# A change to a kernel

A Trainium2 kernel in raw Bass. Each change is traced through the code before it is run; then its result is given, and at the end why.

## The inputs

From the reference program:

~~~python
D_MODEL = 1024
BATCH = 1
SEQ = 1024
DEPTH = 1
CONV_W = D_MODEL // 2
N_HEADS = 8
HEAD_DIM = (D_MODEL - CONV_W) // N_HEADS
ATTN_W = N_HEADS * HEAD_DIM
IN_COLS = 3 * CONV_W + 3 * ATTN_W
CONV_K = 3
D_FF = 2816
PLE_DIM = 256
DILATED_PAIRS = ((128, 1), (512, 4), (2048, 16))
BLOCK = 128
EPS = 1e-6
CHUNK = 64
Q_BLOCK = 128
HEAD_DIM_2 = 64
MIX_WIDTH = D_MODEL
A_WIDTH = MIX_WIDTH // 2
B_WIDTH = MIX_WIDTH - A_WIDTH
A_HEADS = A_WIDTH // HEAD_DIM_2
B_HEADS = B_WIDTH // HEAD_DIM_2
KV_LATENT = 128
IDX_HEADS = 4
IDX_DIM = 32
TOPK_MAX = 256
NUM_BUCKETS = 32
MAX_DISTANCE = 128
ROPE_BASE = 10000.0
RMS_EPS = 1e-6
GN_EPS = 1e-5
FFN_HIDDEN = ((-(-(8 * D_MODEL) // 3) + 255) // 256) * 256
IN_SIZES = [A_WIDTH, KV_LATENT, IDX_HEADS * IDX_DIM, IDX_DIM, IDX_HEADS,
            B_WIDTH, B_WIDTH, B_WIDTH, B_WIDTH]
IN_WIDTH = sum(IN_SIZES)
IN_OFFSETS = [int(o) for o in np.cumsum(IN_SIZES)[:-1]]
_drawn_inputs = setup_inputs
def setup_inputs(seed=0):
    out = dict(first_inputs(seed))
    for name, value in second_inputs(seed + 1).items():
        if name != "x":
            out[name + "_2"] = value
    return out
def setup_inputs(seed=0):
    import zlib
    import numpy as np
    out = dict(_drawn_inputs(seed))
    spreads = {}
    factors = {'conv_b': 8.0,
     'ffn_conv_b': 8.0,
     'g_ple': 7.038,
     'norm1_w_2': 4.484,
     'q_norm_w_2': 8.0,
     'k_norm_w_2': 8.0,
     'kv_norm_w_2': 8.0,
     'rel_bias_2': 8.0,
     'ret_gn_w_2': 8.0,
     'ret_gn_b_2': 8.0,
     'norm2_w_2': 5.919}
    for name, (base, spread) in spreads.items():
        noise = np.random.default_rng([zlib.crc32(name.encode()), seed]).standard_normal(out[name].shape)
        drawn = base * np.exp(spread * noise) if base else spread * noise
        out[name] = __import__('jax').numpy.asarray(drawn.astype(out[name].dtype))
    for name, factor in factors.items():
        out[name] = (out[name] * factor).astype(out[name].dtype)
    return out
~~~

## The kernel

This version passes the check below. Parts that the changes do not touch are left out, as marked.

~~~python
import concourse.bass as bass
from concourse import mybir
ALU = mybir.AluOpType
ACT = mybir.ActivationFunctionType
F32 = mybir.dt.float32
# ... lines 6 to 11 stand in the diff
GROUPS = [(0, 2), (2, 6), (6, 10), (10, 14), (14, 18), (18, 22)]
NF = 22
COLS = [("g_mix", 8), ("g_ffn", 8), ("g_ple", 8), ("norm1_w_2", 8), ("norm2_w_2", 8),
        ("conv_w", 12), ("conv_b", 4), ("ffn_conv_w", 66), ("ffn_conv_b", 22),
# ... lines 16 to 34 left out
class Plan:
    def __init__(self, nc):
        self.nc, self.sems, self.book, self.held = nc, {}, {}, {}
        for name in ("w_hi", "w_lo", "sq", "add", "std", "rstd", "ntmp", "h_hi", "h_lo", "hn_a", "hn_v", "evict",
                     "gate", "mul", "resid", "att_max", "att_exp", "att_pt", "att_ptv", "att_rec", "att_out", "mask", "bias",
# ... lines 40 to 62 left out
    def up(self, sem, *key, also=None):
        s = self.sems[sem]
        s.n = self.held[sem[1]] if sem[0] == "free" else s.n + s.step
        for name in (key, also):
            assert name is None or self.book.setdefault(name, (sem, s.n)) == (sem, s.n), name
        return s.handle, s.step
    def at(self, *key):
        sem, n = self.book.get(key, ("w_hi", 1)) if self.counting else self.book[key]
        if sem[0] == "full":
            self.held[sem[1]] = n
        return self.sems[sem].handle, n
# ... lines 74 to 84 left out
class Weave:
# ... lines 86 to 89 left out
    def tick(self):
        if self.line:
            try:
                next(self.line[0])
            except StopIteration:
                self.line.pop(0)
    def drain(self):
        while self.line:
            self.tick()
def walk(nk, pace, slots, tick, piece=None):
    for kk in range(nk):
# ... lines 101 to 104 left out
        if kk in slots:
# ... lines 106 to 152 left out
ATT2 = [(h, i) for i in range(8) for h in range(8)]
SOFF = {}
_at = 0
for _i in range(2, 8):
    SOFF[_i] = _at
# ... lines 158 to 200 left out
def memory(k):
    nc = k.nc
    size = {F32: 4, F32R: 4, I32: 4}
    def put(name, shape, at, dt=F32):
        n = size[dt]
        for s in shape[1:]:
            n *= s
        return nc.alloc_sbuf_tensor_at(name, shape, dt, offset=at), (at + n + 31) // 32 * 32
    at = 16512
    k.Hh, at = put("Hh", [128, 8, T], at, F32R)
    k.Hl, at = put("Hl", [128, 8, T], at, F32R)
    k.Wr, at = put("Wr", [128, 3, 1024], at)
    k.Wh, at = put("Wh", [128, 3, 1024], at, F32R)
    k.Wl, at = put("Wl", [128, 3, 1024], at, F32R)
    k.acc, at = put("acc", [128, T], at)
    k.rr, at = put("rr", [128, T], at)
    k.K1, at = put("K1", [128, 4, 512], at)
    k.cols, at = put("cols", [128, NCOL], at)
    k.mats, at = put("mats", [128, NMAT], at)
    k.sml, at = put("sml", [128, 512], at)
    base = at
    k.PS = nc.alloc_psum_tensor("PS", [128, 4096], F32)
    k.KT, at = put("KT", [128, 4, T], base)
    k.X1, _ = put("X1", [128, 8, T], at)
    k.QT, at = put("QT", [128, 4, T], at)
    k.Vt, at = put("Vt", [128, 8, 512], at)
    k.PP, _ = put("PP", [128, 3, T], at)
    k.HS, _ = put("HS", [128, 6, 512], at)
    at += 12 * T
    k.PT, at = put("PT", [128, 2, T], at)
    k.KSa = [put(f"KSa{z}", [128, T], base + 4 * T * z, F32R)[0] for z in range(2)]
    k.KSr, _ = put("KSr", [128, T], base + 8 * T)
    k.QHa, _ = put("QHa", [128, T], base + 12 * T, F32R)
    k.QLa, _ = put("QLa", [128, T], base + 28 * T, F32R)
    k.QLr, _ = put("QLr", [128, T], base + 28 * T)
    k.YX, at = put("YX", [128, T], at)
    k.YC, at = put("YC", [128, 2, T], at)
    k.ZC, at = put("ZC", [128, T + 2], at)
    k.mn, at = put("mn", [128, 64], at)
    k.sx, at = put("sx", [128, 64], at)
    k.rx, at = put("rx", [128, 64], at)
    k.TN, at = put("TN", [128, 512], at)
    k.X2, at = put("X2", [128, 8, T], base)
    k.T3, _ = put("T3", [128, 4, 2, 512], base, F32R)
    k.T4, _ = put("T4", [128, 4, 2, 512], base + 16 * T, F32R)
    k.T2, _ = put("T2", [128, 4, 2, 512], at, F32R)
    k.G1, at = put("G1", [128, 4, T], at)
    home = at
    k.RW, at = put("RW", [128, 2, 2, T], at)
    k.SW, at = put("SW", [128, 3, 512], at)
    k.GB, at = put("GB", [128, 2, T], at)
    k.TU, at = put("TU", [128, 2, 512], at)
    k.T12, _ = put("T12", [128, 3, 2, 512], at - 12 * T, F32R)
    k.T12b, _ = put("T12b", [128, 2, 512], 16512 + 64 * T + 36 * T + 12 * T, F32R)
    ring = 16512 + 64 * T
    k.RG, _ = put("RG", [128, 9, 2, 512], ring, F32R)
    k.SG = (nc.alloc_sbuf_tensor_at("SG0", [128, T + 2], F32, offset=ring + 36 * T + 4 * T),
            nc.alloc_sbuf_tensor_at("SG1", [128, T + 2], F32, offset=at))
    k.VW, _ = put("VW", [128, 3, 512], ring + 36 * T + 10 * T)
    k.R2, _ = put("R2", [128, 3, 2, 512], ring)
    k.G0h, _ = put("G0h", [128, 8, T], 16512)
    k.G0l, _ = put("G0l", [128, 8, T], 16512 + 32 * T)
    k.G2, _ = put("G2", [128, 4, T], base)
    k.XA, _ = put("XA", [128, 8, T], home)
    k.PR, at = put("PR", [128, 2, T], base)
    k.Ph, at = put("Ph", [128, 2, T], at, F32R)
    k.Pl, at = put("Pl", [128, 2, T], at, F32R)
    k.SGP, at = put("SGP", [128, 2, T], at)
    k.KS, at = put("KS", [128, T], base, F32R)
    k.VA, at = put("VA", [128, 8, 64], at)
    k.SC, at = put("SC", [128, 4224], at)
    k.IW, at = put("IW", [128, 8, 4], at)
    late = at
    k.IQh, at = put("IQh", [128, 512], late, F32R)
# ... lines 275 to 286 stand in the diff
    k.RB, at = put("RB", [128, T], late + 58 * T + 384)
    k.TJ, _ = put("TJ", [128, 512], at)
    k.rb, at = put("rb", [32, 8 + 384], at)
    k.VB, at = put("VB", [128, 2, 8, 128], late)
    k.DQ, at = put("DQ", [128, 1536], at)
    k.CS, at = put("CS", [128, 2, T], at)
    k.QR, at = put("QR", [128, 2, T], at)
    k.KR, at = put("KR", [128, 2, T], at)
    k.GG, at = put("GG", [128, 2, T], at)
    k.YT, at = put("YT", [128, 8, 128], at)
    k.K2, at = put("K2", [128, 2, 512], at)
    k.SD, at = put("SD", [128, 2, 256], at)
    k.KD, at = put("KD", [128, 2, 128], at)
    k.ST, at = put("ST", [128, 2, 128], at)
    k.bst, at = put("bst", [128, 16, 6], at)
# ... lines 302 to 304 left out
    k.QH, at = put("QH", [128, 8, 128], late, F32R)
    k.MN, at = put("MN", [128, 2, 256], at)
    k.PT2, at = put("PT2", [128, 2, T], at)
    k.BN, at = put("BN", [128, 8, 256], late + 14 * T)
    k.QL, at = put("QL", [128, 8, 128], at, F32R)
    mm = []
    for z in (0, 2, 1, 3):
        t, at = put(f"MM{z}", [128, T], at)
        mm.append((z, t))
    k.MM = [t for _, t in sorted(mm, key=lambda x: x[0])]
    k.YA2, at = put("YA2", [128, 2, 512], at)
    k.PP2, at = put("PP2", [128, 3, T], at)
    k.QS, at = put("QS", [128, 2, 512], tail)
    k.mn2, at = put("mn2", [128, 64], at)
# ... lines 319 to 325 stand in the diff
    ga = COL["g_out_attn"]
    k.ga = k.cols[:, ga:ga + 4].rearrange("p (c n) -> p c n", n=1).to_broadcast([128, 4, 128])
    def ps(b, n=512):
# ... lines 329 to 344 left out
    def hn_eps(tag, t):
        if tag == "qk":
            return 3 + t % 2, QK_TILES[t][1], "mix"
        return {"c": ((2, 7)[t % 2], t, "n1"), "qa": (2, QA_TILES[t % 8][1], "n1")}.get(tag)
    def q_raw(t):
        a, z = t % 6 // 2, t % 2
        return (k.rr, k.GG[:, 0, :], k.KR[:, 0, :])[a][:, half_of(z)]
    def q_in(n):
        return k.QS[:, n % 2, :] if n < 4 else k.K1[:, 2 + n % 2, :]
# ... lines 354 to 360 stand in the diff
        return (k.G2, k.G1)[g % 2][:, q, :].rearrange("p (h n) -> p h n", h=2)
    def down_raw(v):
        slot = k.R2[:, raw_slot(raw_load(v))].rearrange("p a n -> p (a n)")
# ... lines 364 to 373 left out
    def wide(a, r):
        steps = ATT1 if a == 1 else ATT2
        return max((s for s in range(r) if steps[s][1] > 3), default=None)
    def biased(s):
        h, i = ATT2[s]
        at = 512 * (h // 2 % 2) if i < 4 else 0
        return k.MM[2 * (i % 2) + h % 2][:, at:at + 128 * (i + 1)]
    def score_bank(s):
        return ((4, 5) if ATT2[s][1] < 4 else (4, 0))[s % 2]
    def out_bank(s):
        return 7 if ATT2[s][1] < 4 and s % 2 == 0 else 3
# ... lines 385 to 391 left out
def tables(k):
    k.last = {"mix": 7, "conv": 3, "ffn": 7, "ple": 7, "n1": 7, "n2": 7}
    prior = {"conv": "mix", "ffn": "conv", "ple": "ffn", "n1": "ple", "n2": "n1"}
# ... lines 395 to 398 left out
    squares += [("n1", half, m) for c, m, half in PLE_TILES if c == "p" and m]
# ... lines 400 to 404 left out
    def sq_at(tag, kx, n):
        return n % 2 + 2 * (tag == "n1" and kx == 7)
    k.sq_at = sq_at
    def tmp_free(kind, tag, half, kx):
        if kind == "sq":
            n = k.sq_no[tag, half, kx]
            if tag == "n1" and kx == 7:
                return [("fp", "ffn", NF - 1, 3)]
            out = [("acc",) + squares[n - 2]] if n >= 2 else []
            if tag == "n2" and squares[n - 2][0] == "n1":
# ... lines 415 to 427 left out
    def sum_free(tag, half):
        if tag == "mix":
            return []
        return [("stat", prior[tag], half)] + ([("chosen", 7)] if tag == "n2" else [])
    def root_free(tag, half):
        return [] if tag == "mix" else [("spread", prior[tag], half)]
    def h_free(tag, half, kx):
        return {"conv": [("conv", "b", 3, 1)], "ffn": [("out", "ffn", 7, half)],
                "ple": [("d", "ffn", 4 + half, 7, 1)], "n1": [("ple", "g", 7, half)], "n2": [("out", "n2", 7, half)]}[tag]
    def hn_free(tag, t):
        if tag == "qk":
            return [("hn_turn", "qk", t - 6)] if t >= 6 else []
# ... lines 440 to 447 stand in the diff
        p = {"k": "q", "v": "k"}[c]
        n = k.rot_no(p, j, 1)
        return [("rot_in", n - 1, 3), ("rot_in", n, 3), ("rot_mul", p, j, 1)]
# ... lines 451 to 454 left out
def tensor(pe, k):
    at, up, ps, col1, ident = k.at, k.up, k.ps, lambda j, n: k.mat("col1", j, n), k.ident
    uses = [0] * 8
    bg = Weave()
# ... lines 459 to 465 left out
    def product(parts, nk, half, slots=(), pace=3, order=None, fresh=None):
        slots = dict(slots)
        banks = [bank.next() for _ in parts]
        def piece(kk):
            kx = order[kk] if order else kk
            for (u, (xh, xl), key, last), b in zip(parts, banks):
                if kk == 0:
# ... lines 473 to 481 left out
                pe.matmul(ps(b), k.Wl[:, s, wc], xh[:, kx, sl], start=kk == 0, stop=False)
                pe.matmul(ps(b), k.Wh[:, s, wc], xl[:, kx, sl], start=False, stop=False)
                i = pe.matmul(ps(b), k.Wh[:, s, wc], xh[:, kx, sl], start=False, stop=kk == nk - 1)
                if kk == nk - 1:
# ... lines 486 to 488 left out
    def stat(tag, half):
        b = 3 + half
        take(b)
        pe.wait_ge(*at("acc", tag, half))
        for i in range(4):
            c = 512 * half + 128 * i
            m = pe.matmul(k.PS[:, 512 * b + i:512 * b + i + 1], k.acc[:, c:c + 128], col1(4 if tag == "conv" else 0, 1),
                          start=True, stop=True)
        m.then_inc(*up(("full", b), "stat", tag, half))
# ... lines 498 to 513 left out
    def hn_turn(tag, t, b):
# ... lines 515 to 518 left out
        m.then_inc(*up(("full", b), "hn_turn", tag, t))
# ... lines 520 to 522 left out
    def qk_slot(t):
        for x in due(16, t, 2, 4):
            hn_turn("qk", x, 5 + x % 2)
# ... lines 526 to 529 left out
    for t, (n, half) in enumerate(QK_TILES):
# ... lines 531 to 555 left out
    def attention1():
        n = len(ATT1)
        for s in range(n + 3):
# ... lines 559 to 569 left out
            if s < n:
                h, i = ATT1[s]
                W = 128 * (i + 1)
# ... lines 573 to 577 left out
                for c in range(0, W, 512):
                    w = min(512, W - c)
                    o, kk = k.PS[:, 512 * 4 + c:512 * 4 + c + w], k.KSa[h % 2][:, c:c + w]
# ... lines 581 to 596 left out
        for _ in range(17):
# ... lines 598 to 613 left out
    for j in range(4):
        for c in "cxb":
# ... lines 616 to 619 left out
            if (c, j) == ("x", 3):
                bg.drain()
# ... lines 622 to 626 left out
        for t, (m, half) in enumerate(OUT_TILES):
# ... lines 628 to 705 left out
        for g, m, half in DOWN_TILES:
# ... lines 707 to 723 left out
    for t, (c, m, half) in enumerate(PLE_TILES):
# ... lines 725 to 751 left out
    def iw_turn(half):
# ... lines 753 to 758 left out
        m.then_inc(*up(("full", b), "iw_turn", half))
# ... lines 760 to 766 left out
    def index_scores():
        n = 0
        for i in range(2, 8):
            W = 128 * (i + 1)
# ... lines 771 to 802 left out
    def keys():
        pe.wait_ge(*at("d_kv_in"))
        for half in range(2):
# ... lines 806 to 809 left out
            pe.matmul(ps(b), k.wkv[:, 0:128], k.CT[:, half_of(half)], start=True, stop=True).then_inc(
# ... lines 811 to 826 left out
    bg.drain()
    def retention(j):
        y = j % 2
        for c in range(8):
# ... lines 831 to 852 left out
            m.then_inc(*up(("full", 5), "rt_y", n))
# ... lines 854 to 859 left out
        for _ in range(2):
# ... lines 861 to 868 left out
    for j in range(4):
        for c in "qkvg":
# ... lines 871 to 875 left out
            if c == "v":
                for half in range(2):
# ... lines 878 to 881 left out
                    for i in range(4):
                        m = pe.transpose(ps(b)[:, 128 * i:128 * i + 128],
                                         k.rr[:, 512 * half + 128 * i:512 * half + 128 * i + 128], ident)
                    m.then_inc(*up(("full", b), "v_turn", j, half))
        bg.drain()
        bg.add(retention(j))
    def qa_stat(t):
        for x in due(8, t, 0):
            hn_stat("qa", x, 2)
    def qa_turn(t):
        for x in due(8, t, 1):
            hn_turn("qa", x, 2)
    def attention2():
        pe.wait_ge(*k.freed(3, uses[3]))
        n = len(ATT2)
        for s in range(n + 6):
            if s < n:
                h, i = ATT2[s]
# ... lines 900 to 903 left out
                if s == 0:
                    pe.wait_ge(*at("ks"))
# ... lines 906 to 913 left out
            if 2 <= s <= n + 1:
                r = s - 2
                h, i = ATT2[r]
# ... lines 917 to 928 left out
            if s >= 6 and ATT2[s - 6][0] == 7:
                i = ATT2[s - 6][1]
# ... lines 931 to 935 left out
            if 3 <= s < n + 3:
                r = s - 3
                h, i = ATT2[r]
# ... lines 939 to 949 left out
    for t, (j, half) in enumerate(QA_TILES):
        if t == EARLY:
            bg.drain()
            bg.add(attention2())
# ... lines 954 to 959 stand in the diff
    bg.tick()
    qa_turn(9)
    bg.drain()
# ... lines 963 to 969 left out
def vector(dve, k):
    at, up, ps, col, ident = k.at, k.up, k.ps, k.col, k.ident
    bg, bg2 = Weave(), Weave()
    bank = Turn(0, 1, 2)
    def tick():
        bg2.tick()
        bg.tick()
    def add(tag, k_, half, n):
        dve.wait_ge(*at("sq", tag, half, k_))
        sl = half_of(half)
        dve.wait_ge(*at("acc", tag, half, k_ - 1))
        dve.tensor_tensor(k.acc[:, sl], k.acc[:, sl], k.K1[:, k.sq_at(tag, k_, n), :], ALU.add).then_inc(
            *up("add", "acc", tag, half, k_, also=("acc", tag, half) if k_ == k.last[tag] else None))
    def root(tag, half):
        s0, b = 104 + 4 * half, 3 + half
        if tag == "conv":
            dve.wait_ge(*at("stat", tag, half))
# ... lines 987 to 992 left out
    def norm(tag, half, X, gname, tiles):
        sl, b = half_of(half), 5 + half
        for kx in tiles:
# ... lines 996 to 1003 left out
            dve.scalar_tensor_tensor(out=k.K1[:, i, :], in0=X(kx)[:, sl], scalar=col(gname, kx), in1=ps(b), op0=ALU.mult,
                                     op1=ALU.mult).then_inc(*up(("free", b) if last else "ntmp", "nt", tag, half, kx))
            if kx % 3 == 0:
                dve.wait_ge(*at("h_hi", tag, half, kx))
                dve.tensor_tensor(k.Hl[:, kx, sl], k.K1[:, i, :], k.Hh[:, kx, sl].bitcast(F32), ALU.subtract).then_inc(
                    *up("h_lo", "h_lo", tag, half, kx))
    def hn_ms(tag, t, nh=2):
        s0, (b, half, norm) = 128 + 16 * (t % 4), k.hn_eps(tag, t)
# ... lines 1012 to 1023 left out
    def hn_out(tag, t, out, gcol, b):
        dve.wait_ge(*at("hn_turn", tag, t))
# ... lines 1026 to 1031 left out
    for half in range(2):
# ... lines 1033 to 1038 left out
    for half in range(2):
# ... lines 1040 to 1047 left out
        n, half = QK_TILES[t]
# ... lines 1049 to 1071 left out
    def attention1():
        n = len(ATT1)
        for s in range(n + 3):
# ... lines 1075 to 1083 left out
            if s < n:
                h, i = ATT1[s]
                W = 128 * (i + 1)
                dve.wait_ge(*at("att_s", 1, s))
                if i % 4 == 0:
                    dve.wait_ge(*at("tab" if i else "near", h))
                bias = k.TN[:, 512 - W:512] if i < 4 else k.rr[:, T - W:T]
                dve.tensor_tensor_reduce(out=k.PP[:, s % 3, 0:W], in0=k.PS[:, 512 * 4:512 * 4 + W], in1=bias,
                                         scale=-1.0, scalar=3.0e38, op0=ALU.add, op1=ALU.min,
                                         accum_out=k.mn[:, s:s + 1]).then_inc(*up(("free", 4), "att_max", 1, s))
# ... lines 1094 to 1104 left out
        for _ in range(16):
# ... lines 1106 to 1132 left out
    def conv_c(j, half, b):
# ... lines 1134 to 1137 left out
        dve.tensor_tensor(k.ZC[:, 2 + 512 * half:514 + 512 * half], ps(b), k.K1[:, 2 + half, :], ALU.mult).then_inc(
# ... lines 1139 to 1172 left out
    for j in range(4):
        for c in "cxb":
# ... lines 1175 to 1188 left out
            if (c, j) == ("x", 3):
                bg.drain()
# ... lines 1191 to 1205 left out
    def norm_in(tag, half, tiles, between=None):
# ... lines 1207 to 1235 left out
        for t, (m, half) in enumerate(OUT_TILES):
# ... lines 1237 to 1355 left out
        for g, m, half in DOWN_TILES:
# ... lines 1357 to 1376 left out
    def unscaled_low(m, half, tag="ple", gname="g_ple"):
# ... lines 1378 to 1385 left out
    def scaled(m, half, b):
# ... lines 1387 to 1390 left out
        if m >= 2:
            dve.wait_ge(*at("x", "n1", m - 2, half))
        dve.tensor_tensor(k.SGP[:, z, sl], ps(b), k.rr[:, sl], ALU.mult).then_inc(*up(("free", b), "scaled", m, half))
    def projected(m, half, b):
# ... lines 1395 to 1399 left out
        dve.tensor_tensor(k.XA[:, m, sl], k.SGP[:, z, sl], k.XA[:, m, sl], ALU.add).then_inc(*up("resid", "x", "n1", m, half))
    for t, (c, m, half) in enumerate(PLE_TILES):
# ... lines 1402 to 1417 left out
    def n1_root(half):
        root_left("n1", half)
        r = k.sml[:, 112 + 4 * half:116 + 4 * half]
        dve.wait_ge(*at("rstd", "n1", half))
# ... lines 1422 to 1439 left out
    def head_weights(half):
        b = (2, 7)[half]
        dve.wait_ge(*at("iw_turn", half))
        dve.wait_ge(*at("rstd", "n1", half))
# ... lines 1444 to 1446 left out
    def index_scores():
        n = 0
        for i in range(2, 8):
            W = 128 * (i + 1)
# ... lines 1451 to 1468 left out
        for half in range(2):
# ... lines 1470 to 1511 left out
    dve.wait_ge(*at("hn", "kk", 0))
    dve.tensor_tensor(k.KS[64:128, :], k.KA[64:128, :], k.KS[64:128, :].bitcast(F32), ALU.subtract).then_inc(*up("prep_v", "ks"))
    bg.drain()
# ... lines 1515 to 1518 left out
    def topk():
# ... lines 1520 to 1524 left out
        def prior(back=0):
            dve.wait_ge(*at("topk", no[0] - back))
        def count(i, z, value, out):
            W = 128 * (i + 1)
# ... lines 1529 to 1569 left out
        for n, i in ((4, COUNTED[4]), (5, COUNTED[5])):
            W = 128 * (i + 1)
# ... lines 1572 to 1591 left out
    def retention(j):
        y = j % 2
        gcol = k.cols[:, COL["g128"] + j:COL["g128"] + j + 1]
        for c in range(8):
# ... lines 1596 to 1601 left out
            if n >= 2:
                dve.wait_ge(*at("rt_sd", n - 2))
                dve.wait_ge(*at("rt_y", n - 2))
# ... lines 1605 to 1647 left out
        for _ in range(2):
            yield
        for half in range(2):
# ... lines 1651 to 1654 left out
    bg2.add(topk())
    for j in range(4):
# ... lines 1657 to 1661 left out
        bg.drain()
        bg.add(retention(j))
    def qa_ms(t):
        for x in due(8, t, 0):
            hn_ms("qa", x)
    def qa_root(t):
        for x in due(8, t, 0):
            hn_root("qa", x)
    def qa_out(t):
        for x in due(8, t, 1):
            if x == 0:
                dve.wait_ge(*at("gq2"))
            hn_out("qa", x, k.q_raw(x), k.gq2, 2)
    need = k.sml[:, 72:80]
# ... lines 1676 to 1691 stand in the diff
        dve.tensor_tensor_scan(rk, k.one[:, 0:1].to_broadcast([128, W]), eq, 0.0, ALU.mult, ALU.add).then_inc(
            *up("mask", "rank", i))
        yield
        dve.tensor_scalar(sc, sc, th, None, ALU.is_gt, ALU.add, accum_out=need[:, i:i + 1]).then_inc(*up("mask", "above", i))
        dve.wait_ge(*at("above", i))
        dve.tensor_scalar(need[:, i:i + 1], need[:, i:i + 1], -1.0, 256.0, ALU.mult, ALU.add).then_inc(*up("mask", "need", i))
        yield
        dve.wait_ge(*at("need", i))
        dve.scalar_tensor_tensor(out=eq, in0=rk, scalar=need[:, i:i + 1], in1=eq, op0=ALU.is_le, op1=ALU.mult).then_inc(
            *up("mask", "ties", i))
        yield
        dve.wait_ge(*at("ties", i))
        dve.scalar_tensor_tensor(out=sc, in0=eq, scalar=1.0, in1=sc, op0=ALU.subtract, op1=ALU.add).then_inc(
            *up("mask", "chosen", i))
        yield
    def mask(i):
        W = 128 * (i + 1)
# ... lines 1709 to 1714 stand in the diff
            if s < n:
                h, i = ATT2[s]
# ... lines 1717 to 1722 stand in the diff
            if 2 <= s <= n + 1:
                r = s - 2
                h, i = ATT2[r]
                dve.wait_ge(*at("att_exp", 2, r))
# ... lines 1727 to 1731 left out
            if 3 <= s < n + 3:
                r = s - 3
                h, i = ATT2[r]
# ... lines 1735 to 1743 left out
            if s >= 6 and ATT2[s - 6][0] == 7:
                i = ATT2[s - 6][1]
                sl = slice(128 * i, 128 * i + 128)
                dve.wait_ge(*at("ya_turn", i))
# ... lines 1748 to 1753 stand in the diff
            yield
    for i in range(2, 6):
        bg2.add(chosen(i))
    dve.memset(k.one[:, :], 1.0).then_inc(*up("mask", "one"))
    bank.of, bank.n = (0, 1), 0
# ... lines 1759 to 1765 stand in the diff
            bg.add(attention2())
# ... lines 1767 to 1772 stand in the diff
    tick()
    tick()
    qa_out(9)
    while bg.line:
        tick()
    bg2.drain()
# ... lines 1779 to 1781 left out
def scalar(act, k):
    at, up, ps, col, ident = k.at, k.up, k.ps, k.col, k.ident
    bg, bg2 = Weave(), Weave()
    def tick():
        bg.tick()
        bg2.tick()
# ... lines 1788 to 1805 left out
    def square(tag, k_, half, src, ready):
# ... lines 1807 to 1809 left out
        if k_ == 0:
            for e in k.sum_free(tag, half):
                act.wait_ge(*at(*e))
            act.activation(k.acc[:, sl], src, ACT.Square).then_inc(*up("sq", "sq", tag, half, 0, also=("acc", tag, half, 0)))
# ... lines 1814 to 1817 left out
        act.activation(k.K1[:, k.sq_at(tag, k_, n), :], src, ACT.Square).then_inc(*up("sq", "sq", tag, half, k_))
    def root(tag, half):
        s0, b = 104 + 4 * half, 3 + half
        act.wait_ge(*at("stat", tag, half))
# ... lines 1822 to 1827 left out
        act.activation(k.sml[:, s0:s0 + 4], ps(b, 4), ACT.Sqrt, bias=col("eps6")).then_inc(*up(("free", b), "std", tag, half))
    nt = Turn(2, 3)
    def norm(tag, half, tiles):
        sl = half_of(half)
        for kx in tiles:
# ... lines 1833 to 1836 left out
            act.activation(k.Hh[:, kx, sl], k.K1[:, i, :], ACT.Copy).then_inc(*up("h_hi", "h_hi", tag, half, kx))
# ... lines 1838 to 1843 left out
    def hn_root(tag, t, b, one=False):
# ... lines 1845 to 1853 left out
        act.activation(k.sml[:, s0:s0 + 4 * nh], ps(b, 4 * nh), ACT.Sqrt, bias=col("eps6")).then_inc(
# ... lines 1855 to 1871 left out
    for half in range(2):
        for kx in range(2 - 2 * half, 8):
            first_high(half, kx)
    for half in range(2):
# ... lines 1876 to 1878 left out
        n, half = QK_TILES[t]
# ... lines 1880 to 1888 left out
    def row_square(half):
        act.wait_ge(*at("spread", "mix", half))
        act.wait_ge(*at("acc", "mix", 1))
        act.activation(k.K1[:, 2 + half, :], ps(5 + half), ACT.Square).then_inc(*up(("free", 5 + half), "row2", half))
# ... lines 1893 to 1934 left out
    def attention(a, steps, PP, PT, mn, sx, beside=lambda s: None):
        n = len(steps)
        for s in range(n + 3):
# ... lines 1938 to 1946 left out
            if s < n:
                h, i = steps[s]
                W = 128 * (i + 1)
                act.wait_ge(*at("att_max", a, s))
# ... lines 1951 to 1954 left out
    def attention1_turn():
# ... lines 1956 to 1969 left out
        act.activation(k.sml[:, 88:96], k.sml[:, 80:88], ACT.Sqrt, bias=col("eps6"), scale=1.0 / 512).then_inc(
# ... lines 1971 to 1990 left out
    for j in range(4):
        for c in "cxb":
# ... lines 1993 to 2004 left out
            if (c, j) == ("x", 3):
                bg.drain()
# ... lines 2007 to 2035 left out
        for t, (m, half) in enumerate(OUT_TILES):
# ... lines 2037 to 2146 left out
        for g, m, half in DOWN_TILES:
# ... lines 2148 to 2168 left out
    def n1_high(m, half):
        sl = half_of(half)
        act.wait_ge(*at("x", "n1", m, half))
# ... lines 2172 to 2181 left out
    def row(half):
        act.wait_ge(*at("spread", "ple", half))
        act.activation(k.rr[:, half_of(half)], ps(5 + half), ACT.Copy).then_inc(*up(("free", 5 + half), "row", half))
# ... lines 2185 to 2200 left out
    for t, (c, m, half) in enumerate(PLE_TILES):
# ... lines 2202 to 2216 left out
        else:
# ... lines 2218 to 2220 left out
            square("n1", m, half, k.XA[:, m, half_of(half)], [("x", "n1", m, half)])
# ... lines 2222 to 2226 left out
    def row1(half):
        act.wait_ge(*at("spread", "n1", half))
# ... lines 2229 to 2251 left out
    def index_scores():
        n = 0
        for i in range(2, 8):
            W = 128 * (i + 1)
# ... lines 2256 to 2269 left out
    walk(8, 3, {5: lambda: root("n1", 0)}, tick)
# ... lines 2271 to 2274 left out
    walk(8, 3, {1: lambda: row1(0), 2: lambda: root("n1", 1), 6: lambda: row1(1)}, tick)
# ... lines 2276 to 2289 left out
    hn_in("c", 1, k.CT[:, half_of(1)], ps(b), b, ("c", 1))
    tick()
    def c_cast():
# ... lines 2293 to 2298 stand in the diff
    def values():
        act.wait_ge(*at("va"))
        act.activation(k.VA[:, :, :], ps(2).rearrange("p (i n) -> p i n", i=8), ACT.Copy).then_inc(*up(("free", 2), "va_out"))
    use()
    walk(8, 2, {1: c_cast}, tick)
    copied(k.rr, 0, ("rt", "q", 0, 0), ("rw", "q", 0, 0))
    tick()
    walk(8, 2, {1: kk_in, 4: lambda: hn_root("kk", 1, 7), 6: values}, tick)
    copied(k.rr, 1, ("rt", "q", 0, 1), ("rw", "q", 0, 1))
    tick()
    hn_cast("kk", 1)
    hn_root("kk", 0, 2)
    hn_cast("kk", 0)
    act.wait_ge(*at("hn", "kk", 0))
    act.wait_ge(*at("hn", "kk", 1))
    act.activation(k.KS[:, :], k.KA[:, :], ACT.Copy).then_inc(*up("prep_a", "ks_hi"))
    bg.drain()
    def retention(j):
        y = j % 2
        for c in range(8):
# ... lines 2319 to 2328 left out
            act.wait_ge(*at("rt_y", n))
# ... lines 2330 to 2336 left out
        for _ in range(2):
            yield
        act.wait_ge(*at("rt_turn", j))
        for half in range(2):
            if j:
                act.wait_ge(*at("rt_b", j - 1, half))
            act.activation(k.K2[:, half, :], ps(3 + half), ACT.Identity, bias=col("ret_gn_b_2", j),
                           scale=col("ret_gn_w_2", j)).then_inc(*up(("free", 3) if half else "ret_a", "rt_gn", j, half))
        yield
    def topk():
# ... lines 2347 to 2349 left out
        for bit in range(31, -1, -1):
            for i in (7, 5):
# ... lines 2352 to 2357 left out
                act.activation(k.TJ[:, :].bitcast(BF16)[:, 0:W], k.SC[:, SOFF[i]:SOFF[i] + W], ACT.Sign, bias=cand[:, n:n + 1],
# ... lines 2359 to 2361 left out
    bg2.add(topk())
    def gate_silu(j):
        for half in range(2):
# ... lines 2365 to 2368 left out
    for j in range(4):
        y = j % 2
        for c in "qkvg":
# ... lines 2372 to 2374 left out
            for half in range(2):
# ... lines 2376 to 2387 left out
                else:
                    copied(k.rr, half, ("rt", c, j, half), ("rw", c, j, half))
                tick()
            if c == "v":
                for half in range(2):
                    b = bank.next()
                    act.wait_ge(*at("v_turn", j, half))
                    if j >= 2 and half == 0:
                        act.wait_ge(*at("rt_y", 8 * (j - 2) + 7))
# ... lines 2397 to 2401 left out
        bg.drain()
        bg.add(retention(j))
    def qa_slot(t):
        for x in due(8, t, 1):
            hn_cast("qa", x)
        for x in due(8, t, 0):
            hn_root("qa", x, 2)
# ... lines 2409 to 2415 left out
    def split_b(n):
        j, half = n % 4, n // 4
        act.wait_ge(*at("b_in", n))
        act.activation(k.Hh[:, 4 + j, half_of(half)], k.K1[:, n % 2, :], ACT.Copy).then_inc(*up("h_hi", "b_hi", j, half))
    def attention2():
        n = len(ATT2)
        gen = attention(2, ATT2, k.PP2, k.PT2, k.mn2, k.sx2)
        for s in range(n + 6):
            if s < n:
                h, i = ATT2[s]
# ... lines 2426 to 2431 left out
            for _ in gen:
                break
            if 4 <= s < n + 4:
                h, i = ATT2[s - 4]
                if h == 4:
                    split_b(i)
            if s >= 6:
                h, i = ATT2[s - 6]
# ... lines 2440 to 2445 left out
    for t in range(8):
        use()
        if t == EARLY:
            bg.drain()
            bg2.drain()
# ... lines 2451 to 2459 left out
            act.wait_ge(*at("rt_turn", 2))
        if t >= 6:
            act.wait_ge(*at("q_stored", t - 6))
# ... lines 2463 to 2468 stand in the diff
    qa_slot(9)
    bg.drain()
    bank.of, bank.n = (0, 1, 2), 0
    out_projection("n2", {})
    feed_forward("n2", False, None)
def gpsimd(pool, k):
    at, up, mat = k.at, k.up, k.mat
    bg = Weave()
# ... lines 2477 to 2491 left out
    def add(tag, k_, half):
        n, sl = k.sq_no[tag, half, k_], half_of(half)
        pool.wait_ge(*at("sq", tag, half, k_))
        pool.wait_ge(*at("acc", tag, half, k_ - 1))
        pool.tensor_tensor(k.acc[:, sl], k.acc[:, sl], k.K1[:, k.sq_at(tag, k_, n), :], ALU.add).then_inc(
            *up("sum", "acc", tag, half, k_, also=("acc", tag, half) if k_ == k.last[tag] else None))
    nt = Turn(2, 3)
    def norm(tag, half, tiles):
        sl = half_of(half)
        for kx in tiles:
            i = nt.next()
            if kx % 3:
                pool.wait_ge(*at("h_hi", tag, half, kx))
                pool.tensor_tensor(k.Hl[:, kx, sl], k.K1[:, i, :], k.Hh[:, kx, sl].bitcast(F32), ALU.subtract).then_inc(
# ... lines 2506 to 2541 left out
    for j in range(4):
        for c in "cxb":
            use()
            for half in range(2):
                walk(8, 3 if (c, j) == ("b", 3) else 2, {}, bg.tick)
                if c == "b" and 0 < j < 3:
                    add("conv", j, half)
                    pool.wait_ge(*at("acc", "conv", half, j))
# ... lines 2550 to 2558 left out
            if (c, j) == ("x", 3):
                bg.drain()
# ... lines 2561 to 2580 left out
        for t, (m, half) in enumerate(OUT_TILES):
# ... lines 2582 to 2609 left out
                pool.tensor_tensor(GB[:, f % 2, h0], VW[:, 2, :], GB[:, f % 2, h0], ALU.mult).then_inc(*up("mult", "mult0", tag, f))
# ... lines 2611 to 2622 left out
        for g, m, half in DOWN_TILES:
# ... lines 2624 to 2664 left out
    for t, (c, m, half) in enumerate(PLE_TILES):
# ... lines 2666 to 2672 left out
        if c == "p" and 0 < m < 6:
            add("n1", m, half)
    use()
    use(1)
    for half in range(2):
# ... lines 2678 to 2681 left out
    def rotary(c, j, dst):
        for half in range(2):
            n, sl = k.rot_no(c, j, half), half_of(half)
            other = k.K1[:, 2 + half, :]
            pool.wait_ge(*at("rw", c, j, half))
            if j >= 2 and half == 0:
                pool.wait_ge(*at("rt_y", 8 * (j - 2) + 7))
            pool.tensor_tensor(dst[:, sl], k.rr[:, sl], k.CS[:, 0, sl], ALU.mult).then_inc(*up("rot_g", "rot_mul", c, j, half))
# ... lines 2690 to 2694 left out
            pool.tensor_tensor(dst[:, sl], dst[:, sl], other, ALU.subtract).then_inc(
                *up("rot_g", "rot_added", n, also=(c + "_rot", j, half)))
# ... lines 2697 to 2721 left out
        pool.tensor_tensor(k.QL[:, 4 * g:4 * g + 4, :], k.q_in(n).rearrange("p (h n) -> p h n", h=4),
                           k.QH[:, 4 * g:4 * g + 4, :].bitcast(F32), ALU.subtract).then_inc(*up("q_lo", "q_lo", i, g))
    def b_lo(n):
        j, half = n % 4, n // 4
# ... lines 2726 to 2748 stand in the diff
                h, i = ATT2[s]
                W = 128 * (i + 1)
                nr = min(256, W)
                if h == 0:
                    pool.wait_ge(*at("mask_near", i))
                if s == 8:
                    for t in range(2, 6):
                        pool.wait_ge(*at("q_stored", t))
                if i < 4 and h >= 4:
                    pool.wait_ge(*at("att_max", 2, s - 4))
                if i > 3 and h >= 2:
                    pool.wait_ge(*at("att_max", 2, s - 2))
                pool.tensor_tensor(k.biased(s)[:, W - nr:W], k.MN[:, i % 2, 0:nr], k.BN[:, h, 256 - nr:256],
                                   ALU.add).then_inc(*up("bias", "bias", s))
                if s == 3:
                    q_lo(0, 1)
                if h == 0 and 1 <= i <= 4:
                    q_lo(i, 0)
                if h == 6 and 4 <= i < 7:
# ... lines 2768 to 2777 stand in the diff
                    b_lo(i)
            yield
    for t in range(8):
        use()
        if t == EARLY:
            bg.add(attention2())
            for _ in range(6):
                bg.tick()
    bg.drain()
    out_projection("n2")
    feed_forward("n2", None)
def sync(sp, k):
    at, up, d = k.at, k.up, k.d
    bg = Weave()
# ... lines 2792 to 2809 left out
    for half in range(2):
# ... lines 2811 to 2843 left out
    def tables1():
        for s, (h, i) in enumerate(ATT1):
            if i == 0 and h:
                sp.wait_ge(*at("att_max", 1, s - 1))
                sp.dma_start(k.rr[:, :], d["T1"][h]).then_inc(*up("d_tab", "tab", h))
# ... lines 2849 to 2851 left out
            if i == 4 and h < 7:
                query_load(h + 1, 0)
                sp.wait_ge(*at("att_max", 1, s - 1))
                near_load(h + 1)
            yield
    def near_load(h):
        sp.dma_start(k.TN[:, :], d["T1"][h][:, 512:1024]).then_inc(*up("d_near", "near", h))
# ... lines 2859 to 2870 left out
    sp.dma_start(k.rr[:, :], d["T1"][0]).then_inc(*up("d_tab", "tab", 0))
    bg.add(tables1())
    for j in range(4):
        for c in "cxb":
# ... lines 2875 to 2878 left out
            if (c, j) == ("x", 3):
                bg.drain()
# ... lines 2881 to 2898 left out
        for t, (m, half) in enumerate(OUT_TILES):
# ... lines 2900 to 2966 left out
        for g, m, half in DOWN_TILES:
# ... lines 2968 to 2997 left out
    for t, (c, m, half) in enumerate(PLE_TILES):
# ... lines 2999 to 3003 left out
        if (c, m, half) == ("g", 2, 1):
            for q in range(4):
                sp.wait_ge(*at("hg_lo", "ffn", 5, q))
            sp.dma_start(k.wkv[:, :], d["wkv"]).then_inc(*up("d_kv", "d_kv_in"))
            sp.dma_start(k.rb[:, :], d["rb"]).then_inc(*up("d_rb", "d_rb_in"))
        if c == "p" and half == 1:
            sp.wait_ge(*at("x", "n1", m, 1))
# ... lines 3011 to 3013 left out
    use()
    sp.wait_ge(*at("rel_out", 7))
    sp.dma_start(d["rscr"], k.RR[:, :, :]).then_inc(*up("d_rb", "rel_stored"))
# ... lines 3017 to 3023 stand in the diff
    sp.wait_ge(*at("rel_stored"))
    sp.dma_start(k.DQ[:, :], d["dq"]).then_inc(*up("d_dq", "dq"))
    def retention(j):
        for _ in range(19):
            yield
        sp.wait_ge(*at("rt_b", j, 0))
        sp.wait_ge(*at("rt_b", j, 1))
        sp.dma_start(d["yscr"][j], k.GG[:, j % 2, :]).then_inc(*up(("d_ys", j), "b_stored", j))
        yield
# ... lines 3033 to 3039 stand in the diff
    for j in range(4):
        for c in "qkvg":
            use()
# ... lines 3043 to 3047 left out
        bg.drain()
        bg.add(retention(j))
    def q_store(t):
        for x in due(8, t, 1):
            j, half = QA_TILES[x]
            sp.wait_ge(*at("hn", "qa", x))
            sp.dma_start(d["qscr"][j][:, half_of(half)], k.q_raw(x)).then_inc(*up(("d_qs", x), "q_stored", x))
    def q_load(n):
        i, g = n // 2, n % 2
        if i == 0:
            sp.wait_ge(*at("gg_r", 3, 1))
        if i % 4 == 0:
            sp.wait_ge(*at("q_stored", QA_NO[2 * g, i // 4]))
            sp.wait_ge(*at("q_stored", QA_NO[2 * g + 1, i // 4]))
        if i == 2:
            sp.wait_ge(*at("hn_turn", "qa", 6 + g))
        if i:
            sp.wait_ge(*at("q_hi", i - 1, g))
            sp.wait_ge(*at("q_lo", i - 1, g))
        src = bass.AP(tensor=d["qscr"].tensor, offset=4 * g * 64 * T + 128 * i, ap=[[T, 64], [64 * T, 4], [1, 128]])
        for z in range(2):
            dst = k.q_in(n)[64 * z:64 * z + 64, :].rearrange("p (h n) -> p h n", h=4)
            sp.dma_start(dst, src).then_inc(*up(("d_qb" if z else "d_qa", n % 4), "q_in", n, z))
    def b_load(n):
        j, half = n % 4, n // 4
        if n < 2:
            sp.wait_ge(*at("hn_turn", "qa", 4 + n))
            for x in range(4):
                sp.wait_ge(*at("b_stored", x))
        else:
            sp.wait_ge(*at("b_lo", (n - 2) % 4, (n - 2) // 4))
        sp.dma_start(k.K1[:, n % 2, :], d["yscr"][j][:, half_of(half)]).then_inc(*up(("d_b", n % 4), "b_in", n))
    near = bass.AP(tensor=d["rscr"].tensor, offset=127, ap=[[8 * 384 - 1, 128], [384, 8], [1, 256]])
    sp.wait_ge(*at("rot_added", 15))
# ... lines 3082 to 3093 stand in the diff
    for s in range(n + 3):
        if s < n:
            h, i = ATT2[s]
            if h == 2 and 1 <= i < 7:
                q_load(2 * i + 2)
            if h == 6 and 1 <= i < 7:
# ... lines 3100 to 3106 stand in the diff
    sp.wait_ge(*at("a_lo", 7))
    sp.wait_ge(*at("b_lo", 3, 1))
    sp.wait_ge(*at("bias", 63))
    sp.wait_ge(*at("att_y", 2, 63))
# ... lines 3111 to 3131 left out
def _consts(np):
# ... lines 3133 to 3145 left out
    m["adm"] = np.where((p[:, None] < 64) & (p[None, :] >= 64), f(NEG), f(0)).astype(f)
# ... lines 3147 to 3155 left out
        for half in range(2):
            qd[64 * half:64 * half + 64, j, :] = np.exp((p + 1.0) * lg[2 * j + half])[None, :]
    m["qdec"] = qd.reshape(128, 512).astype(f)
    mats = np.concatenate([m[n] for n, _ in MATS], axis=1)
# ... lines 3160 to 3163 left out
        for half in range(2):
# ... lines 3165 to 3167 left out
    base = np.where(c > 0, np.log(np.maximum(c, 1)), NEG)
    T1 = np.stack([np.where(c > 0, base - (2.0 ** -(n + 1.0)) * dist, NEG) for n in range(8)]).astype(f)
# ... lines 3170 to 3180 left out
def kernel(**inputs):
# ... lines 3182 to 3205 left out
    qa, ckv, iq, ik, iw, qb, kb, vb, gb = (w2[:, o[n]:o[n + 1]] for n in range(9))
# ... lines 3207 to 3238 left out
    d["rscr"] = nc.dram_tensor("rscr", (128, 8, 384), F32, kind="Internal").ap()
# ... lines 3240 to 3244 left out
~~~

## The check

Each version is built for the chip and then run in the instruction-level simulator with its race detector on. The run must end, and the outputs must be finite and agree with the reference within bounds. A version can fail by a data race, a semaphore race, a deadlock, NaN or inf, wrong values, a read of memory that it has not written, or a refusal by the build. The simulator fills memory that was never written with NaN and refuses most reads of bytes that still belong to an earlier tile.

## Change 1, to the kernel above

~~~diff
--- before.py
+++ after.py
@@ -6,6 +6,7 @@
 F32R = mybir.dt.float32r
 I32 = mybir.dt.int32
 BF16 = mybir.dt.bfloat16
+F16 = mybir.dt.float16
 NEG = -1.0e30
 T = 1024
 NH = 8
@@ -275,12 +276,12 @@
     k.IQl, at = put("IQl", [128, 512], at, F32R)
     k.CT, _ = put("CT", [128, T], late)
     k.IX, at = put("IX", [128, 2, T], at)
-    k.KA, _ = put("KA", [128, T], at)
+    k.KA, _ = put("KA", [128, T], late + 26 * T)
     k.IWT, at = put("IWT", [128, T], at)
     k.IWh, at = put("IWh", [128, 512], at, F32R)
     k.IWl, at = put("IWl", [128, 512], at, F32R)
     k.SE, at = put("SE", [128, 4 * 192 + 160], at, F32R)
-    k.wkv, at = put("wkv", [128, 192], at)
+    k.wkv, _ = put("wkv", [128, 192], home + 32 * T)
     k.RR, at = put("RR", [128, 8, 384], home)
     k.IQr, at = put("IQr", [128, 4, T], at, F32R)
     k.IKr, at = put("IKr", [128, T], at, F32R)
@@ -319,7 +320,6 @@
     k.sx2, at = put("sx2", [128, 64], at)
     k.rx2, at = put("rx2", [128, 64], at)
     k.one, _ = put("one", [128, 1], late + 64 * T + 384)
-    k.RK, _ = put("RK", [128, T], late + 22 * T)
     k.rt_both = k.PS[:, 512 * 5:512 * 5 + 384].rearrange("p (h n) -> p h n", h=2)[:, :, 0:64]
     k.gq1, k.gq2 = k.sml[:, 100:101], k.sml[:, 101:102]
     k.YR = k.Vt.rearrange("p a b -> p (a b)").rearrange("p (k n) -> p k n", k=4)
@@ -354,7 +354,7 @@
     def hn_sq(tag, t):
         if tag == "qk":
             return k.HS[:, t % 6, :]
-        return k.K1[:, t % 4 if tag == "qa" else t + 2 if tag == "kk" else t, :]
+        return k.K1[:, t % 4 if tag == "qa" else t, :]
     def stage(g, q):
         if g == 0:
             return k.G0h[:, 4 + 2 * q:6 + 2 * q, 0:512]
@@ -440,8 +440,8 @@
         if tag == "c":
             return [("acc", "n1", 0), ("acc", "n1", 1)]
         if tag == "kk":
-            return []
-        return [("hn_turn", "qa", t - 4) if t >= 4 else ("hn_turn", "c", t) if t < 2 else ("rot_added", 12 + t)]
+            return [("hn_turn", "c", t)]
+        return [("hn_turn", "qa", t - 4) if t >= 4 else ("hn_turn", "kk", t) if t < 2 else ("rot_added", 12 + t)]
     def row_free(c, j):
         if c == "q":
             return [("v_turn", j - 1, 1)] if j else [("scaled", 7, 1)]
@@ -954,6 +954,7 @@
         product([(next(unit), H, ("qa", t), True)], 8, half, {2: lambda t=t: qa_stat(t), 6: lambda t=t: qa_turn(t)},
                 pace=QA_PACE[t])
         bg.tick()
+    bg.tick()
     qa_stat(8)
     qa_turn(8)
     bg.tick()
@@ -1676,16 +1677,12 @@
     def chosen(i):
         W = 128 * (i + 1)
         sc, th = k.SC[:, SOFF[i]:SOFF[i] + W], thr[:, TOP[i]:TOP[i] + 1]
-        eq, rk = k.acc[:, 0:W], (k.RK if i < 6 else k.rr)[:, 0:W]
+        eq, rk = k.acc[:, 0:512].bitcast(BF16)[:, 0:W], k.acc[:, 512:1024].bitcast(F16)[:, 0:W]
         if i == 2:
             dve.wait_ge(*at("thr"))
-            dve.wait_ge(*at("rt_y", 23))
             dve.wait_ge(*at("one"))
         else:
             dve.wait_ge(*at("chosen", i - 1))
-        if i == 6:
-            for t in (0, 1, 6, 7):
-                dve.wait_ge(*at("q_stored", t))
         dve.tensor_scalar(eq, sc, th, None, ALU.is_equal).then_inc(*up("mask", "eq", i))
         yield
         dve.wait_ge(*at("eq", i))
@@ -1709,6 +1706,19 @@
         dve.memset(k.MN[:, i, 0:W], 0.0).then_inc(*up("mask", "mask0", i))
         dve.wait_ge(*at("mask0", i))
         dve.tensor_copy(k.MN[:, i, W - 128:W], k.mat("adm")).then_inc(*up("mask", "mask_near", i))
+    def far(i, z):
+        W = 128 * (i + 1) - 256
+        if z == 0:
+            dve.wait_ge(*at("chosen", i))
+            dve.wait_ge(*at("att_max", 2, 8 * (i - 1) - 1))
+        for y in range(2 if i < 4 else 1):
+            dve.tensor_scalar(k.MM[2 * (i % 2) + z][:, 512 * y:512 * y + W], k.SC[:, SOFF[i]:SOFF[i] + W], -NEG, None,
+                              ALU.mult).then_inc(*up("mask", "far", i, z, y))
+    def near(i):
+        W = 128 * (i + 1)
+        dve.wait_ge(*at("bias", 8 * (i - 2) + 7))
+        dve.tensor_scalar(k.MN[:, i % 2, :], k.SC[:, SOFF[i] + W - 256:SOFF[i] + W], -NEG, None, ALU.mult).then_inc(
+            *up("mask", "mask_near", i))
     def attention2():
         n = len(ATT2)
         for s in range(n + 6):
@@ -1717,6 +1727,8 @@
                 W, b = 128 * (i + 1), k.score_bank(s)
                 dve.wait_ge(*at("att_s", 2, s))
                 dve.wait_ge(*at("bias", s))
+                if h == 0 and i >= 2:
+                    dve.wait_ge(*at("mask_near", i))
                 dve.tensor_tensor_reduce(out=k.PP2[:, s % 3, 0:W], in0=k.PS[:, 512 * b:512 * b + W], in1=k.biased(s),
                                          scale=-1.0, scalar=3.0e38, op0=ALU.add, op1=ALU.min,
                                          accum_out=k.mn2[:, s:s + 1]).then_inc(*up(("free", b), "att_max", 2, s))
@@ -1748,6 +1760,12 @@
                 dve.wait_ge(*at("a_hi", i))
                 dve.tensor_tensor(k.Hl[:, 0:4, sl], ps(2).rearrange("p (c n) -> p c n", c=4), k.Hh[:, 0:4, sl].bitcast(F32),
                                   ALU.subtract).then_inc(*up(("free", 2), "a_lo", i))
+            h, i = ATT2[min(s, n - 1)]
+            if 1 <= i < 7:
+                if h in (1, 2):
+                    far(i + 1, h - 1)
+                if h == 3:
+                    near(i + 1)
             if s == 16:
                 bg2.add(chosen(6))
                 bg2.add(chosen(7))
@@ -1759,7 +1777,6 @@
     for t in range(8):
         if t == EARLY:
             bg.drain()
-            bg2.drain()
             dve.wait_ge(*at("rt_turn", 3))
             mask(0)
             mask(1)
@@ -1767,6 +1784,7 @@
         walk(8, QA_PACE[t], {2: lambda t=t: qa_ms(t), 5: lambda t=t: qa_root(t), 7: lambda t=t: qa_out(t)}, tick)
         bank.next()
         tick()
+    tick()
     qa_ms(8)
     qa_root(8)
     qa_out(8)
@@ -2293,6 +2311,7 @@
         hn_root("c", 1, 7, True)
         hn_cast("c", 1, True)
     def kk_in():
+        act.wait_ge(*at("rel_stored"))
         for half in range(2):
             b = (2, 7)[half]
             hn_in("kk", half, k.KA[:, half_of(half)], ps(b), b, ("kk", half))
@@ -2463,6 +2482,7 @@
         b = bank.next()
         hn_in("qa", t, k.q_raw(t), ps(b), b, ("qa", t))
         tick()
+    tick()
     qa_slot(8)
     tick()
     tick()
@@ -2726,23 +2746,9 @@
         pool.wait_ge(*at("b_hi", j, half))
         pool.tensor_tensor(k.Hl[:, 4 + j, half_of(half)], k.K1[:, n % 2, :], k.Hh[:, 4 + j, half_of(half)].bitcast(F32),
                            ALU.subtract).then_inc(*up("n_lo", "b_lo", j, half))
-    def far(i, z):
-        W = 128 * (i + 1) - 256
-        if z == 0:
-            pool.wait_ge(*at("chosen", i))
-            pool.wait_ge(*at("att_max", 2, 8 * (i - 1) - 1))
-        for y in range(2 if i < 4 else 1):
-            pool.tensor_scalar(k.MM[2 * (i % 2) + z][:, 512 * y:512 * y + W], k.SC[:, SOFF[i]:SOFF[i] + W], -NEG, None,
-                               ALU.mult).then_inc(*up("bias", "far", i, z, y))
-    def near(i):
-        W = 128 * (i + 1)
-        pool.wait_ge(*at("bias", 8 * (i - 2) + 7))
-        pool.tensor_scalar(k.MN[:, i % 2, :], k.SC[:, SOFF[i] + W - 256:SOFF[i] + W], -NEG, None, ALU.mult).then_inc(
-            *up("bias", "mask_near", i))
     def attention2():
         n = len(ATT2)
         pool.wait_ge(*at("bn_in"))
-        pool.wait_ge(*at("chosen", 5))
         q_lo(0, 0)
         for s in range(n + 10):
             if s < n:
@@ -2768,10 +2774,6 @@
                     q_lo(i + 1, 0)
                 if h == (4 if i < 4 else 2) and i:
                     q_lo(i, 1)
-                if 1 <= i < 7 and h in (3, 5):
-                    far(i + 1, h // 5)
-                if 1 <= i < 7 and h == 7:
-                    near(i + 1)
             if 9 <= s < n + 9:
                 h, i = ATT2[s - 9]
                 if h == 4:
@@ -3017,7 +3019,8 @@
     for h in range(4):
         sp.wait_ge(*at("rep_q_out", 1, h))
     sp.wait_ge(*at("rep_k_out", 1))
-    sp.wait_ge(*at("ks"))
+    for half in range(2):
+        sp.wait_ge(*at("iw_turn", half))
     sp.dma_start(k.CS[:, :, :], d["cs"]).then_inc(*up("d_cs", "cs"))
     sp.wait_ge(*at("va_out"))
     sp.wait_ge(*at("score", 7))
@@ -3033,7 +3036,7 @@
     def partners(c, j, half):
         n = k.rot_no(c, j, half)
         sp.wait_ge(*at("rw", c, j, half))
-        sp.wait_ge(*(at("rot_added", n - 2) if n >= 2 else at("hn_turn", "kk", n)))
+        sp.wait_ge(*(at("rot_added", n - 2) if n >= 2 else at("stat", "n1", 1)))
         for z in range(4):
             src, dst = slice(32 * (z ^ 1), 32 * (z ^ 1) + 32), slice(32 * z, 32 * z + 32)
             sp.dma_start(k.K1[dst, 2 + half, :], k.rr[src, half_of(half)]).then_inc(*up(("d_t", half), "rot_in", n, z))
@@ -3082,12 +3085,18 @@
     sp.dma_start(k.BN[:, :, :], near).then_inc(*up("d_bn", "bn_in"))
     for t in range(8):
         use()
+        if t == 6:
+            q_load(2)
+        if t == 7:
+            b_load(0)
+            q_load(3)
         walk(8, QA_PACE[t], {2: lambda t=t: q_store(t)}, bg.tick)
         bg.tick()
         if t == EARLY - 1:
             bg.drain()
-        if t >= 4:
+        if t in (4, 5):
             q_load(t - 4)
+    b_load(1)
     q_store(8)
     q_store(9)
     n = len(ATT2)
@@ -3100,7 +3109,7 @@
                 q_load(2 * i + 3)
         if s >= 3:
             h, i = ATT2[s - 3]
-            if h == 1:
+            if h == 1 and i > 1:
                 b_load(i)
     use()
     use(1)
~~~

### Trace

1. The diff, hunk by hunk.
 - F16 dtype is added.
 - `KA` moves to `late + 26 * T`, `wkv` to `home + 32 * T`; `RK` goes.
 - `hn_sq`: "kk" squares use `K1[t]`, not `K1[t+2]`. `hn_free`: kk waits for `hn_turn c t`; early qa waits for `hn_turn kk t`.
 - PE, DVE and ACT each get one more tick before the qa work of slot 8 (`qa_stat(8)`, `qa_ms(8)`, `qa_slot(8)`).
 - `chosen`: eq is BF16 in acc's first half, rk F16 in its second; the waits on `rt_y 23` and `q_stored` go.
 - `far`/`near` move from Pool (semaphore bias) to DVE (semaphore mask); DVE waits for `mask_near`; `bg2.drain()` goes.
 - ACT `kk_in` waits for `rel_stored`.
 - Pool loses `chosen 5`.
 - SP: `cs` waits for `iw_turn` instead of `ks`; the first partners wait for `stat n1 1`; `q_load`/`b_load` are retimed.

2. Addresses. X2 is 32T and G1 16T, so home = base+48T. KS 4T, VA 2T, SC 16896 and IW 128 bytes give late = base+23168, so home = late+25984 = late+25.375T. KA covers late+26T..30T, which is home+0.625T..4.625T. That is inside RR (home..home+12T) and is exactly `QR[:,1,:]` (VB 8T, DQ 6T, CS 8T, QR from 22T).

3. Can KA's write hit RR while it is being stored? `act.wait_ge(*at("rel_stored"))` stands before both `hn_in("kk")` calls, and SP issues that DMA before its waits on `rep_q_out` and `iw_turn`. The store needs `rel_out 7`, an earlier stage, so no cycle is visible.

4. KA's end of life: rotary q at j=1 writes `QR[:,1]`. DVE's `ks` reads KA, and SP no longer waits for `ks`. Pool waits for `rw q 1 half` from ACT. ACT read KA itself for `ks_hi` earlier in its queue. For the DVE read: ACT's topk, ticked from j=0, reads `cand[:, n:n+1]`, which belongs to the DVE topk traced after `ks`. An ACT wait on that carries `ks` to `rw q 1` and so to Pool. The wait's line is left out, but the dependency is in the printed operand.

5. CS is late+14T..22T. It overlaps IWT (12..16T), IWh, IWl (to 20T) and SE (20T..23.625T). `rep_q_out`, `rep_k_out` and both `iw_turn` cover their readers; PE matmuls complete in program order, so the IWh/IWl products precede `iw_turn`. DQ (8..14T) comes later on SP, after `score 7`. KA no longer lies there.

6. wkv: base+80T, 768 bytes. XA ends at home+32T, IKr likewise; RB starts at late+58T+384 = home+33T. No overlap. It does lie over TU/T12 of the feed-forward. The load sits at PLE tile (g,2,1), after `hg_lo ffn 5 q`, several weight units into PLE, whose H itself needs `("d","ffn",4+half,7,1)`. The exact `use()` waits are left out; `rb` is loaded at the same point over SG1. ST and bst later cover wkv, after the `keys` and `values` products on PE.

7. K1. c and kk both use slots 0 and 1, and kk waits for `hn_turn c t`, the release convention of HS (`hn_turn qk t-6`). qa 0,1 wait for `hn_turn kk`; qa 2,3 for `rot_added 14,15`. Slots 2 and 3 last held n1's kx=7 squares (`sq_at` gives 2 or 3). `stat n1 1` follows both acc sums, so partners may write.

8. `chosen`. acc[:,0:512] viewed as BF16 has 1024 columns and the other half as F16 the same; W reaches 1024. The ranks are at most 1024 and F16 is exact to 2048; the scan computes in fp32 and eq is 0 or 1. The Trainium skill states that VectorE computes in fp32, so the output type only rounds exact integers. th, sc and need stay F32. rr and QR[0] are no longer touched, so dropping `q_stored` and `rt_y 23` fits. The `stat n1` reads of acc before it are ordered through `rstd n1`, for which DVE waited. A scan with a 16-bit output is no accum_out; nothing printed shows a builder refusal.

9. Pool without `chosen 5`. RK was late+22T..26T, QL's bytes, so that hazard is gone. But `chosen 5` also carried `rt_y 23`: QL overlays QR[0], read by retention 2. Does `bn_in` carry it? The wait just before its load is `rot_added 15`, and Pool's own rotary reached `rt_y 15`. However, q_lo subtracts QH, so it needs `q_hi` from ACT, and ACT's retention 2 ran `act.wait_ge(*at("rt_y", n))` up to 23 and was drained before the qa phase. Ordered. MM0 over QR[1] needs `rt_turn 3`, which `mask_near 0` carries.

10. Self-deadlock: `far(2,0)` on DVE waits for `chosen 2`, which DVE must itself have issued. `tick` runs bg2 before bg. A `chosen` takes 5 yields plus one tick to pop, so chosen 2,3,4,5 are issued at bg2 ticks 5,11,17,23, chosen 6,7 (added at s=16) at 29,35. far(2,0) is at s=9, bg2 tick 10 or later; far(3) at s=17, tick 18; far(4) tick 26; far(5) tick 34; far(6) s=41, tick 42; far(7) tick 50. Each comes after, without counting the ticks before EARLY. A topk still queued at EARLY would eat the first margin; its length is left out, but all of tiles 0 to EARLY-1 and fifteen of the sixteen qkvg units tick it first.

11. MM and MN hazards. far(i+1) at h=1,2 of row i waits for `att_max 8i-1`, the last reader of row i-1 with that parity. Columns [0:W-256] are disjoint from Pool's near columns. near(i+1) at h=3 waits for `bias 8(i-1)+7`, the last reader of that MN slot; of att_max Pool needs only up to s-4 or s-2 for it, so no cycle is visible there. Pool's h=0 bias of row i waits for `mask_near i`, a DVE increment after the row i-2 wait, so its overwrite is ordered. DVE's reduce of row i waits for `mask_near i`, the same counter and engine as far, so the same-engine read-after-write has a semaphore. far(3) over MM2/MM3 (KR[0], GG[0], holding q_raw) follows `att_max 15`, hence bias 8, hence `q_stored 2..5`. All mask increments now come from DVE, bias ones from Pool.

12. The SP retiming. q_load(2) at t=6 waits for `q_hi/q_lo(0,0)`, and q_load(3) at t=7 for `(0,1)`: ACT issues the `q_hi`, and Pool issues the `q_lo` at once and at s=3 of its six ticks, needing q_in 0 and 1 loaded after t=4 and t=5. SP's `use()` for t=7 precedes q_load(3), so the weights other engines need are out. b_load(0) and b_load(1) wait for `hn_turn qa 4,5` and b_stored; the loop skips i of 0 and 1, so each is loaded once.

13. Extra ticks: PE, DVE and ACT each gain one at the same place, so the turns of bank 2 (qa against ya_turn) keep one order across the engines.

14. Weighing: no fault follows from the printed lines. The riskiest access is KA's new home under `QR[:,1]`, closed by ACT's topk operand `cand` and `rw q 1`; next is DVE waiting on its own `chosen`, closed by the tick count. Left-over doubt sits with the topk length at EARLY and wkv over T12. A pass is expected.

Verdict before the run: it passes the check (chance of passing: 77 in 100).

### Result

The version passed the check.

## Why change 1 passed

A near version failed with a data race:

~~~text
RaceCondition: Single-core race (core 0)
READ(wkv_117) without proper synchronization with prior op WRITE(QR_127) which is Pool instruction #409, but this READ is only synchronized with Pool instructions through #405.
Prior Instruction I-7620 :  PL TensorTensor wait:S[s_free1]>=69 out=[dt.float32@QR_127_set:[[2048, 128], [1, 512]]] in=[dt.float32@rr_55_set:[[1024, 128], [1, 512]], dt.float32@CS_126_set:[[2048, 128], [1, 512]]] op=AluOpType.mult  update:S[s_rot_g]++1
[cut]
~~~

From that version to this one:

~~~diff
--- before.py
+++ after.py
@@ -282,5 +282,5 @@
     k.IWl, at = put("IWl", [128, 512], at, F32R)
     k.SE, at = put("SE", [128, 4 * 192 + 160], at, F32R)
-    k.wkv, at = put("wkv", [128, 192], at)
+    k.wkv, _ = put("wkv", [128, 192], home + 32 * T)
     k.RR, at = put("RR", [128, 8, 384], home)
     k.IQr, at = put("IQr", [128, 4, T], at, F32R)
@@ -441,5 +441,5 @@
             return [("acc", "n1", 0), ("acc", "n1", 1)]
         if tag == "kk":
-            return [("hn_turn", "c", t), ("rel_stored",)]
+            return [("hn_turn", "c", t)]
         return [("hn_turn", "qa", t - 4) if t >= 4 else ("hn_turn", "kk", t) if t < 2 else ("rot_added", 12 + t)]
     def row_free(c, j):
@@ -2312,4 +2312,5 @@
         hn_cast("c", 1, True)
     def kk_in():
+        act.wait_ge(*at("rel_stored"))
         for half in range(2):
             b = (2, 7)[half]
~~~

It could most easily break where the cosine table is loaded earlier. SP now waits for `sp.wait_ge(*at("iw_turn", half))` instead of `ks` before loading CS, so Pool's rotary for q, j = 0 can write `QR[:,0]` (late+22T to 26T) while PE still has the `c`-derived products to read from wkv.

In the near version `k.wkv, at = put("wkv", [128, 192], at)` follows SE, at late+23.625T to 24.375T, inside `QR[:,0]`. Its message is that pair: a READ of wkv against Pool's I-7620, which multiplies rr by CS into QR; likely the q, j = 0 rotary. The sync reaches only Pool #405, the write is #409.

The passing version has `put("wkv", [128, 192], home + 32 * T)`: late+57.375T to 58.125T, past XA and IKr, below RB at home+33T, and out of QR. The kernel before the change had the near version's wkv address; there the CS load waited for `ks`, which held the rotary back (likely after those reads; PE's lines are partly omitted).

The other difference, `rel_stored` moved from `hn_free` to the head of `kk_in`, guards KA's write over RR; the message does not concern it.

The deciding rule comes from code and message: a read by one engine and a write by another of overlapping bytes need an ordering wait.

On a chip. No chip run of this version is shown, and a pass in the simulator leaves that open.

The trace in hindsight. The forecast was right. Step 6 decided it: wkv's new bytes and their neighbours recount correctly, as do step 2's home = late+25.375T and step 10's `chosen` ticks 5, 11, 17, 23, 29, 35. The trace did not say why wkv had to leave its slot: step 5 weighed the earlier CS load against the CS bytes only, not against the rotary into `QR[:,0]` that it releases. Step 4 rested on omitted topk waits, step 5 on omitted IWh/IWl/SE readers, step 6 on omitted `use()` waits, step 10 on the topk length. The pass settles, for the simulator, KA under `QR[:,1]`, wkv over the old TU bytes, and DVE waiting on its own `chosen`.

To carry over. When a load's wait is relaxed, list every later writer that this load was holding back, and check each of their destinations against buffers, however small, that another engine may still be reading.
